# Moving part of the down-projection weight sums from the up-projection loop into the mixer heads, one set per iteration

A Trainium2 kernel in raw Bass, reviewed for correctness before it was run.

## The reference

~~~python
import jax, jax.numpy as jnp
from jax import lax
import numpy as np
D_MODEL = 2048
BATCH = 1
SEQ = 256
DEPTH = 1
CHUNK = 64
D_MIX = D_MODEL
D_MLSTM = D_MIX // 2
MLSTM_HEADS = 4
MLSTM_HEAD_DIM = D_MLSTM // MLSTM_HEADS
D_LRU = D_MIX - D_MLSTM
LRU_BLOCKS = 8
LRU_BLOCK_DIM = D_LRU // LRU_BLOCKS
LRU_CONV = 4
LRU_C = 8.0
D_FF = 5632
FFN_CONV = 3
EPS = 1e-6
PROJ_COLS = 4 * D_MLSTM + 2 * MLSTM_HEADS + 2 * D_LRU
kernel_name = "hymba_mlstm_rglru_convffn"
def rmsnorm(x, g):
    xf = x.astype(jnp.float32)
    r = xf * lax.rsqrt(jnp.mean(xf * xf, axis=-1, keepdims=True) + EPS)
    return (r * g.astype(jnp.float32)).astype(x.dtype)
def causal_dwconv(x, w, b):
    K = w.shape[0]
    S = x.shape[1]
    xp = jnp.pad(x, ((0, 0), (K - 1, 0), (0, 0)))
    out = b + xp[:, 0:S, :] * w[0]
    for j in range(1, K):
        out = out + xp[:, j:j + S, :] * w[j]
    return out
def mlstm_chunkwise(q, k, v, i_pre, f_pre, head_g):
    B, S, H, dh = q.shape
    NC, L = S // CHUNK, CHUNK
    f32 = jnp.float32
    def to_chunks(t):
        t = t.astype(f32).reshape((B, NC, L, H) + t.shape[3:])
        return jnp.moveaxis(t, 3, 1)
    q = to_chunks(q) * (MLSTM_HEAD_DIM ** -0.5)
    k, v = to_chunks(k), to_chunks(v)
    ig = to_chunks(i_pre)
    logf = jax.nn.log_sigmoid(to_chunks(f_pre))
    b = jnp.cumsum(logf, axis=-1)
    b_tot = b[..., -1]
    w_end = b_tot[..., None] - b + ig
    m_loc = jnp.max(w_end, axis=-1)
    e_end = jnp.exp(w_end - m_loc[..., None])
    C_loc = jnp.einsum('bhcl,bhclk,bhclv->bhckv', e_end, k, v)
    n_loc = jnp.einsum('bhcl,bhclk->bhck', e_end, k)
    def step(carry, inp):
        C, n, m = carry
        bt, ml, Cl, nl = inp
        m_new = jnp.maximum(bt + m, ml)
        a = jnp.exp(bt + m - m_new)
        c = jnp.exp(ml - m_new)
        C_new = a[..., None, None] * C + c[..., None, None] * Cl
        n_new = a[..., None] * n + c[..., None] * nl
        return (C_new, n_new, m_new), (C, n, m)
    init = (jnp.zeros((B, H, dh, dh), f32), jnp.zeros((B, H, dh), f32), jnp.zeros((B, H), f32))
    xs = (jnp.moveaxis(b_tot, 2, 0), jnp.moveaxis(m_loc, 2, 0),
          jnp.moveaxis(C_loc, 2, 0), jnp.moveaxis(n_loc, 2, 0))
    _, (C_prev, n_prev, m_prev) = lax.scan(step, init, xs)
    C_prev = jnp.moveaxis(C_prev, 0, 2)
    n_prev = jnp.moveaxis(n_prev, 0, 2)
    m_prev = jnp.moveaxis(m_prev, 0, 2)
    causal = jnp.tril(jnp.ones((L, L), dtype=bool))
    D = b[..., :, None] - b[..., None, :] + ig[..., None, :]
    D = jnp.where(causal, D, -jnp.inf)
    m_inter = b + m_prev[..., None]
    m_t = jnp.maximum(m_inter, jnp.max(D, axis=-1))
    Wqk = jnp.einsum('bhctk,bhcsk->bhcts', q, k) * jnp.exp(D - m_t[..., None])
    e_inter = jnp.exp(m_inter - m_t)
    num = (jnp.einsum('bhcts,bhcsv->bhctv', Wqk, v)
           + e_inter[..., None] * jnp.einsum('bhctk,bhckv->bhctv', q, C_prev))
    den = jnp.sum(Wqk, axis=-1) + e_inter * jnp.einsum('bhctk,bhck->bhct', q, n_prev)
    h = num / jnp.maximum(jnp.abs(den), jnp.exp(-m_t))[..., None]
    h = h * lax.rsqrt(jnp.mean(h * h, axis=-1, keepdims=True) + EPS)
    h = h * head_g.astype(f32)[None, :, None, None, :]
    return jnp.moveaxis(h, 1, 3).reshape(B, S, H * dh)
def rglru(x_r, conv_w, conv_b, wa, ba, wx, bx, lam):
    B, S, _ = x_r.shape
    f32 = jnp.float32
    xc = causal_dwconv(x_r.astype(f32), conv_w.astype(f32), conv_b.astype(f32))
    xb = xc.reshape(B, S, LRU_BLOCKS, LRU_BLOCK_DIM)
    r = jax.nn.sigmoid(jnp.einsum('bsni,nij->bsnj', xb, wa.astype(f32)).reshape(B, S, D_LRU) + ba)
    i = jax.nn.sigmoid(jnp.einsum('bsni,nij->bsnj', xb, wx.astype(f32)).reshape(B, S, D_LRU) + bx)
    log_a = -LRU_C * r * jax.nn.softplus(-lam.astype(f32))
    a = jnp.exp(log_a)
    u = jnp.sqrt(-jnp.expm1(2.0 * log_a)) * (i * xc)
    def combine(e1, e2):
        a1, b1 = e1
        a2, b2 = e2
        return a1 * a2, a2 * b1 + b2
    _, h = lax.associative_scan(combine, (a, u), axis=1)
    return h
def setup_inputs(seed: int = 0) -> dict:
    key = jax.random.key(seed)
    ks = jax.random.split(key, 24)
    f32 = jnp.float32
    def nrm(k, shape, scale):
        return jax.random.normal(k, shape, f32) * scale
    x = jax.random.normal(ks[0], (BATCH, SEQ, D_MODEL), f32)
    norm_mix_g = 1.0 + nrm(ks[1], (DEPTH, D_MODEL), 0.02)
    w_in = nrm(ks[2], (DEPTH, D_MODEL, PROJ_COLS), D_MODEL ** -0.5)
    i_bias = nrm(ks[3], (DEPTH, MLSTM_HEADS), 0.1)
    f_bias = jnp.linspace(3.0, 6.0, MLSTM_HEADS, dtype=f32)[None, :] + nrm(ks[4], (DEPTH, MLSTM_HEADS), 0.1)
    b_gate_m = jnp.concatenate([i_bias, f_bias], axis=-1)
    mlstm_norm_g = 1.0 + nrm(ks[5], (DEPTH, MLSTM_HEADS, MLSTM_HEAD_DIM), 0.02)
    lru_conv_w = nrm(ks[6], (DEPTH, LRU_CONV, D_LRU), LRU_CONV ** -0.5)
    lru_conv_b = nrm(ks[7], (DEPTH, D_LRU), 0.01)
    lru_wa = nrm(ks[8], (DEPTH, LRU_BLOCKS, LRU_BLOCK_DIM, LRU_BLOCK_DIM), LRU_BLOCK_DIM ** -0.5)
    lru_ba = nrm(ks[9], (DEPTH, D_LRU), 0.01)
    lru_wx = nrm(ks[10], (DEPTH, LRU_BLOCKS, LRU_BLOCK_DIM, LRU_BLOCK_DIM), LRU_BLOCK_DIM ** -0.5)
    lru_bx = nrm(ks[11], (DEPTH, D_LRU), 0.01)
    u = jax.random.uniform(ks[12], (DEPTH, D_LRU), f32, 0.9, 0.999)
    a_base = u ** (1.0 / LRU_C)
    lru_lambda = jnp.log(a_base) - jnp.log1p(-a_base)
    w_out = nrm(ks[13], (DEPTH, D_MIX, D_MODEL), D_MIX ** -0.5)
    norm_ffn_g = 1.0 + nrm(ks[14], (DEPTH, D_MODEL), 0.02)
    w_up = nrm(ks[15], (DEPTH, D_MODEL, 2 * D_FF), D_MODEL ** -0.5)
    ffn_conv_w = nrm(ks[16], (DEPTH, FFN_CONV, D_FF), FFN_CONV ** -0.5)
    ffn_conv_b = nrm(ks[17], (DEPTH, D_FF), 0.01)
    w_down = nrm(ks[18], (DEPTH, D_FF, D_MODEL), D_FF ** -0.5)
    norm_final_g = 1.0 + nrm(ks[19], (D_MODEL,), 0.02)
    return {"x": x, "norm_mix_g": norm_mix_g, "w_in": w_in, "b_gate_m": b_gate_m,
            "mlstm_norm_g": mlstm_norm_g, "lru_conv_w": lru_conv_w, "lru_conv_b": lru_conv_b,
            "lru_wa": lru_wa, "lru_ba": lru_ba, "lru_wx": lru_wx, "lru_bx": lru_bx,
            "lru_lambda": lru_lambda, "w_out": w_out, "norm_ffn_g": norm_ffn_g, "w_up": w_up,
            "ffn_conv_w": ffn_conv_w, "ffn_conv_b": ffn_conv_b, "w_down": w_down,
            "norm_final_g": norm_final_g}
def reference(x, norm_mix_g, w_in, b_gate_m, mlstm_norm_g, lru_conv_w, lru_conv_b,
              lru_wa, lru_ba, lru_wx, lru_bx, lru_lambda, w_out, norm_ffn_g, w_up,
              ffn_conv_w, ffn_conv_b, w_down, norm_final_g):
    B, S, _ = x.shape
    H, dh = MLSTM_HEADS, MLSTM_HEAD_DIM
    split_at = [D_MLSTM, 2 * D_MLSTM, 3 * D_MLSTM, 4 * D_MLSTM,
                4 * D_MLSTM + 2 * H, 4 * D_MLSTM + 2 * H + D_LRU]
    for l in range(DEPTH):
        n1 = rmsnorm(x, norm_mix_g[l])
        proj = n1 @ w_in[l]
        q, k, v, o_pre, if_pre, x_r, g_r = jnp.split(proj, split_at, axis=-1)
        if_pre = if_pre.astype(jnp.float32) + b_gate_m[l].astype(jnp.float32)
        i_pre, f_pre = if_pre[..., :H], if_pre[..., H:]
        h_m = mlstm_chunkwise(q.reshape(B, S, H, dh), k.reshape(B, S, H, dh),
                              v.reshape(B, S, H, dh), i_pre, f_pre, mlstm_norm_g[l])
        h_m = jax.nn.sigmoid(o_pre.astype(jnp.float32)) * h_m
        h_r = rglru(x_r, lru_conv_w[l], lru_conv_b[l], lru_wa[l], lru_ba[l],
                    lru_wx[l], lru_bx[l], lru_lambda[l])
        h_r = h_r * jax.nn.gelu(g_r.astype(jnp.float32))
        mix = jnp.concatenate([h_m, h_r], axis=-1).astype(x.dtype)
        x = x + mix @ w_out[l]
        n2 = rmsnorm(x, norm_ffn_g[l])
        gate, up = jnp.split(n2 @ w_up[l], 2, axis=-1)
        gate = causal_dwconv(gate, ffn_conv_w[l], ffn_conv_b[l])
        x = x + (jax.nn.silu(gate) * up) @ w_down[l]
    return rmsnorm(x, norm_final_g)
_drawn_inputs = setup_inputs
def setup_inputs(seed=0):
    import zlib
    import numpy as np
    out = dict(_drawn_inputs(seed))
    spreads = {}
    factors = {'norm_mix_g': 3.001,
     'mlstm_norm_g': 18.877,
     'lru_conv_b': 3.18,
     'lru_ba': 39.115,
     'lru_bx': 29.799,
     'norm_ffn_g': 3.978,
     'ffn_conv_b': 24.074,
     'norm_final_g': 8.469}
    for name, (base, spread) in spreads.items():
        noise = np.random.default_rng([zlib.crc32(name.encode()), seed]).standard_normal(out[name].shape)
        drawn = base * np.exp(spread * noise) if base else spread * noise
        out[name] = __import__('jax').numpy.asarray(drawn.astype(out[name].dtype))
    for name, factor in factors.items():
        out[name] = (out[name] * factor).astype(out[name].dtype)
    return out
~~~

## The kernel before

This version passed the check below.

Parts that the change does not touch are left out, as marked.

~~~python
from contextlib import ExitStack
import concourse.bass as bass
from concourse import mybir
F32 = mybir.dt.float32
F32R = mybir.dt.float32r
ALU = mybir.AluOpType
ACT = mybir.ActivationFunctionType
P = 128
D = 2048
S = 256
KT = D // P
ROWS = S // P
H = 4
DH = 256
D_M = H * DH
D_L = D - D_M
LBLK = D_L // P
TAPS = 4
D_FF = 5632
FT = D_FF // P
FTAPS = 3
EPS = 1e-6
LRU_C = 8.0
RING = 4
CH = 4
COLS = 256
WROW = COLS + 4 * 4
HALF = CH * COLS
BANK = 512
MIX_GROUPS = 6
OUT_BODIES = KT // RING
UP_ITERS = D_FF // COLS
RUNS, RUN_PAIRS = 4, 3
PAIRS = RUNS * RUN_PAIRS
RUN_TILES = RING + 2 * RUN_PAIRS
RUN_ITERS = RUN_TILES // 2
PAIR_SLOTS = 4
RUN_SLOTS = RING + PAIR_SLOTS * RUN_PAIRS
ACT_SLOTS = FT + 2 * PAIRS
DOWN_BODIES = (FT - 2 * PAIRS) // RING
UP_UNITS = 2 * RING * (UP_ITERS - 1)
SUMS_AT = [1 + (UP_UNITS - 9) * t // (2 * PAIRS - 1) for t in range(2 * PAIRS)]
SUMS_STORE = 6
G_MIX = 0
G_OUT = G_MIX + H * MIX_GROUPS
G_UP = G_OUT + 2 * OUT_BODIES
G_DOWN = G_UP + 2 * UP_ITERS
G_END = G_DOWN + 2 * DOWN_BODIES
NOT_BANKED = 2 * OUT_BODIES
FREE_AT_START = 2
B11, B22, B21, T1, T3, T2, T4 = 0, 1, 2, 4, 5, 6, 7
PLAIN, SUMS = 3, 4
S_WEIGHTS = 8
A21, A11, A22, A12, S1, S3, S2, S4 = range(8)
A_COLS = 7 * P
S_PARTS, T_SUMS, S_STEPS, S_LOADS = 4, 3, 2, 32
S_BANKS = 4
BANK_A, BANK_C, BANK_D, BANK_E = range(S_BANKS)
PAR_GMIX = 0
PAR_GFFN = PAR_GMIX + KT
PAR_HEAD = PAR_GFFN + KT
PAR_LRU = PAR_HEAD + 2 * H
LRU_PAR = 8
PAR_FFN = PAR_LRU + LBLK * LRU_PAR
FFN_PAR = 4
PAR_GATE = PAR_FFN + FT * FFN_PAR
NPAR = PAR_GATE + 1
F_ROW = 32
C_ID, C_TRI = 0, P
NCONST = 2 * P
SSQ, BASE, STD, C_EPS, RSTD, WARM, C_TINY, SSQ_LAST = 0, 4, 6, 8, 10, 12, 13, 14
PIECES = [[(0, HALF), (HALF, D)], [(0, HALF), (HALF, HALF + BANK), (HALF + BANK, D)]]
Y_PIECES = [(0, COLS), (COLS, HALF), (HALF, HALF + COLS), (HALF + COLS, D)]
X_PIECES = [[(0, BANK), (BANK, D)], [(0, BANK), (BANK, BANK + 768), (BANK + 768, D)]]
WARM_UP, KEEP_WARM = 6, 2
TINY = 1e-34
FLOOR_LN = 47.0
# ... lines 78 to 85 left out
def hybrid_block(nc, x, w_in, w_out, w_up, w_down, wa, wx, gate_w, par_in, const_in, gfin_in, out):
    with ExitStack() as ctx:
        def sem(name):
            return ctx.enter_context(nc.semaphore(name))
        def sb(name, shape, dt=F32, where=ctx):
            return where.enter_context(nc.sbuf_tensor(name, shape, dt))
# ... lines 92 to 165 left out
        sums_dram = nc.dram_tensor("sums", [RUNS * 2 * RUN_PAIRS, P, SUMS * BANK], F32, kind="Internal").ap()
        rows_dram = nc.dram_tensor("rows", [H, S], F32, kind="Internal").ap()
        ps = ctx.enter_context(nc.psum_tensor("ps", [P, 8, BANK], F32))
        B_SC, B_R, B_PV, B_DEN = 4, 5, 6, 7
        H_DEN, H_EPS, H_SSQ, H_STD, H_RSTD = range(5)
        B_I = B_SC
# ... lines 172 to 214 left out
        E2 = Steps(pe_step, E1.end(H), "row0_0 " + early + "row0_1 row1_1 " + late + "rB")
        A2 = Steps(act_step, A1.end(H), "warm sq0_0 sq1_0 " + early + "sq0_1 sq1_1 sq1_2 " + late + "std0 std1")
        V2 = Steps(dve_step, V1.end(H), "out0_0 out1_0 " + early + "base out0_1 out1_1 out1_2 base1 fpad " + late + rows)
        A3 = Steps(act_step, A2.end(), "silu")
        V3 = Steps(dve_step, V2.end(), "fr c0_0 c1_0 c0_1 c1_1 c0_2 c1_2 act")
        L3 = Steps(pool_step, L1.end(H), "fs_r")
        ED = Steps(pe_step, E2.end(), "row0_0 row0_1 row1_1")
        A4 = Steps(act_step, A3.end(UP_ITERS), "copy0 warm sq0_0 sq1_0 copy1 sq0_1 std0 y0_0 y0_1 sq1_1 sq1_2 std1 y1_0 y1_1")
        of_pairs = " ".join(f"{name}{{0}}" for name in ("xa", "u", "xu", "z", "xz", "xd")) + " "
        V4 = Steps(dve_step, V3.end(UP_ITERS), of_pairs.format(0) + "out0_0 out1_0 " + of_pairs.format(1) + "base out0_1 rstd0 y0_2 y0_3 out1_1 out1_2 base1 rstd1 y1_2 y1_3")
        L4 = Steps(pool_step, L3.end(UP_ITERS), "xg0 xg1")
        def at_start(run):
            return isinstance(run, int) and run == 0
        def place_of(i):
            return i % 2
        def nth_there(half, run, i):
            return (run + half * RUNS) * ((RUN_PAIRS + 1 - place_of(i)) // 2) + i // 2
        def nth_pair(half, run, i):
            return run * RUN_PAIRS + (half * PAIRS + i)
        raw_flat = raw[:].rearrange("p s n -> p (s n)")
        pair_raw = s_raw[:], raw_flat
        pair_w = s_w[:], w[:].rearrange("p s c a n -> p (s c a n)").rearrange("p (m a n) -> p m a n", m=S_WEIGHTS, a=2)
        pair_act = s_act[:], aT[:].rearrange("p s a n -> p (s a n)").rearrange("p (a n) -> p a n", a=2)
        def pair_source(run, i):
            first = run * RUN_SLOTS + (RING + PAIR_SLOTS * i)
            return act[:, bass.ds(first, PAIR_SLOTS), :].rearrange("p k n -> p (k n)")[:, P:P + A_COLS]
        def first_place(k):
            bank = (4, 5, 6, 2)[k] if k < CH else (7, 3, 4, 5, 6, 7)[k // 2 - 2]
            return ps[:, bank, 0:S] if k < CH else ps[:, bank, k % 2 * S:(k % 2 + 1) * S]
        def last_in_bank(k):
            return k if k < CH else k | 1
        def freed(n):
            return n + (1 + FREE_AT_START)
        def after(eng, steps, name, i=0):
            eng.wait_ge(steps.sem, steps.after(name, i))
# ... lines 250 to 259 left out
        def _(sp):
            x_rows = x.rearrange("a (r p) d -> p (a r) d", p=P)
            def load_x(first, last, landed):
                sp.dma_start(xres[:, :, first:last], x_rows[:, :, first:last]).then_inc(landed, 16)
            def load_first(s, c, landed):
                sp.dma_start(raw[:, s, c * COLS:c * COLS + BANK].rearrange("p (c n) -> p c n", c=CH // 2),
                             in_v[s, :, c:c + CH // 2, COL_V:COL_V + COLS]).then_inc(landed, 16)
            def load(group, s, src, dst):
                sp.wait_ge(lo_ready, group * RING + s + 1)
                sp.dma_start(dst, src).then_inc(raw_landed[s], 16)
            in_v = w_in.rearrange("(s c p) n -> s p c n", c=CH, p=P)
            up_v = w_up.rearrange("(s c p) n -> s p c n", c=CH, p=P)
            def load_group(group, view, col, behind=None):
                for s in range(RING):
                    load(group, s, view[s, :, :, bass.ds(col, COLS)],
                         raw[:, s, :].rearrange("p (c n) -> p c n", c=CH))
                    if behind:
                        behind(s)
            def load_body(group, weights, first, half, pair_before=None):
                rows = weights.rearrange("(k p) n -> p k n", p=P)
                for s in range(RING):
                    src, dst = rows[:, bass.ds(first + s, 1), half * HALF:(half + 1) * HALF], raw[:, s, :].rearrange("p (b n) -> p b n", b=1)
                    if pair_before is None:
                        load(group, s, src, dst)
                    else:
                        sp.wait_ge(s_lo_ready, pair_before * S_PARTS + (1 if s < 2 else S_PARTS))
                        sp.dma_start(dst, src).then_inc(raw_landed[s], 16)
            down_rows = w_down.rearrange("(k p) n -> k p n", p=P)
            def load_for_sums(t, row):
                run, q = divmod(t, 2 * RUN_PAIRS)
                half, i = divmod(q, RUN_PAIRS)
                k = run * RUN_TILES + (RING + 2 * i) + row
                if t:
                    sp.wait_ge(t_summed, T_SUMS * (t - 1) + (T_SUMS if row else 1))
                sp.dma_start(s_raw[:, row * HALF:(row + 1) * HALF], down_rows[k, :, half * HALF:(half + 1) * HALF]).then_inc(t_raw_landed, 16)
            def store_sums(t, part):
                sp.wait_ge(t_summed, T_SUMS * t + (T_SUMS if part else 1))
                sp.dma_start(sums_dram[t, :, part * HALF:(part + 1) * HALF], s_raw[:, (2 + part) * HALF:(3 + part) * HALF]).then_inc(t_stored, 16)
            def load_pair(half, run, i):
                place, p = place_of(i), nth_pair(half, run, i)
                cols = half * HALF
                k = run * RUN_TILES + (RING + 2 * i)
                dst = pair_raw[place]
                upper = down_rows[bass.ds(k, 1), :, cols + BANK:cols + HALF].rearrange("k p n -> p (k n)")
                lower = down_rows[bass.ds(k + 1, 1), :, cols:cols + HALF].rearrange("k p n -> p (k n)")
                sums = sums_dram[bass.ds(run * (2 * RUN_PAIRS) + (half * RUN_PAIRS + i), 1)].rearrange("t p n -> p (t n)")
                if i == 1:
                    g = run + (G_DOWN + half * DOWN_BODIES)
                    sp.wait_ge(lo_ready, g * RING + (RING + 2))
                elif i:
                    sp.wait_ge(s_lo_ready, p * S_PARTS + (1 - 2 * S_PARTS))
                elif half or not at_start(run):
                    sp.wait_ge(s_lo_ready, p * S_PARTS + (1 - S_PARTS))
                sp.dma_start(dst[:, 0:BANK], upper).then_inc(plain_landed[place], 16)
                sp.dma_start(dst[:, BANK:BANK + HALF], lower).then_inc(plain_landed[place], 16)
                if i == 1:
                    sp.wait_ge(lo_ready, g * RING + 2 * RING)
                elif i:
                    sp.wait_ge(s_lo_ready, p * S_PARTS - S_PARTS)
                elif half or not at_start(run):
                    sp.wait_ge(s_lo_ready, p * S_PARTS)
                sp.dma_start(dst[:, 2 * HALF:4 * HALF], sums).then_inc(sums_landed[place], 16)
            COL_Q, COL_K, COL_V, COL_O, COL_XR, COL_GR = 0, D_M, 2 * D_M, 3 * D_M, 4 * D_M + 2 * H, 4 * D_M + 2 * H + D_L
            wa_v = wa.rearrange("(i b) k j -> i k b j", b=2)
            wx_v = wx.rearrange("(i b) k j -> i k b j", b=2)
            def load_head(i, last):
                g0 = i * MIX_GROUPS + 3
                for g, col in enumerate((COL_O, COL_XR, COL_GR)):
                    load_group(g0 + g, in_v, i * COLS + col)
                    if g == 0:
                        sp.wait_ge(pe_step, E1.after("lru", i - 1))
                        for n, view in enumerate((wa_v, wx_v)):
                            sp.dma_start(lru_w[:, :, n, :], view[bass.ds(i, 1)].rearrange("i k b j -> k (i b) j")).then_inc(lru_w_landed, 16)
                if not last:
                    for g, col in enumerate((COL_V, COL_Q, COL_K)):
                        load_group(g0 + 3 + g, in_v, i * COLS + (col + COLS))
            load_x(0, COLS, x_first_landed)
            sp.wait_ge(lo_ready, RING)
            load_first(0, 0, w_first_landed[0])
            load_x(COLS, BANK, x_landed[0])
            load_first(0, CH // 2, raw_landed[0])
            for s in range(1, RING):
                load_x(s * BANK, (s + 1) * BANK, x_landed[s])
                load_first(s, 0, w_first_landed[s])
                load_first(s, CH // 2, raw_landed[s])
            load_group(1, in_v, COL_Q)
            load_group(2, in_v, COL_K)
            with sp.Fori(0, H - 1) as i:
                load_head(i, False)
            load_head(H - 1, True)
            for half in range(2):
                with sp.Fori(0, OUT_BODIES) as b:
                    load_body(b + (G_OUT + half * OUT_BODIES), w_out, b * RING, half)
            def load_up(j, g, behind=None):
                load_group(j * 2 + (G_UP + g), up_v, j * COLS + g * D_FF, behind)
            for g in range(2):
                load_up(0, g)
            after(sp, A2, "std1")
            for j in range(1, UP_ITERS):
                for g in range(2):
                    def sums_of(s, unit=(2 * (j - 1) + g) * RING):
                        here = unit + s
                        for part in range(2):
                            if here + 1 - part in SUMS_AT:
                                load_for_sums(SUMS_AT.index(here + 1 - part), part)
                            if here - SUMS_STORE - part in SUMS_AT:
                                store_sums(SUMS_AT.index(here - SUMS_STORE - part), part)
                    load_up(j, g, sums_of)
            load_body(G_DOWN, w_down, 0, 0)
            sp.wait_ge(t_stored, 32 * 2 * PAIRS)
            def load_pairs(half, run):
                for i in range(RUN_PAIRS):
                    load_pair(half, run, i)
            for half in range(2):
                g0 = G_DOWN + half * DOWN_BODIES
                load_pairs(half, 0)
                with sp.Fori(1, RUNS) as run:
                    load_body(run + g0, w_down, run * RUN_TILES, half, nth_pair(half, run, -2))
                    load_pairs(half, run)
                load_body(g0 + RUNS, w_down, RUNS * RUN_TILES, half, nth_pair(half, RUNS, -2))
                for b in range(RUNS + 1, DOWN_BODIES):
                    load_body(g0 + b, w_down, FT + (b - DOWN_BODIES) * RING, half)
                if half == 0:
                    load_body(g0 + DOWN_BODIES, w_down, 0, 1)
            for r in range(ROWS):
                for steps, c in ((V4, 2), (A4, 0), (V4, 3), (A4, 1)):
                    if (r, c) != (1, 1):
                        after(sp, steps, f"y{r}_{c}")
                        store(sp, r, c)
            sp.wait_ge(stored, 16 * ROWS * len(Y_PIECES))
        @block.scalar
        def _(act_e):
# ... lines 392 to 394 left out
            def round_units(group, slots=range(RING), empty=False):
                for s in slots:
# ... lines 397 to 399 left out
                    act_fn(w[:, s, :, 0, :], raw[:, s, :].rearrange("p (c n) -> p c n", c=CH)).then_inc(hi_ready, 1)
            def round_tiles(src, first, slots=range(RING)):
                for s in slots:
                    act_fn(aT[:, s, 0, :], src[:, bass.ds(first + s, 1), :].rearrange("p a n -> p (a n)")).then_inc(a_hi_ready, 1)
            def copy_half(group, pair, dst):
                act_e.wait_ge(unit_used, group * RING + 2 * RING)
                act_fn(dst, ps[:, 2 * pair:2 * pair + 2, 0:COLS]).then_inc(half_copied, 1)
            def squares(A, r, n, V=None):
                if V:
# ... lines 409 to 566 left out
            head(H - 1, True)
            def prepare_body(src, group, first, pair_before=None):
                for s in range(RING):
                    if pair_before is not None:
                        act_e.wait_ge(s_used, pair_before * S_STEPS + (1 if s < 2 else S_STEPS))
                    round_units(group, [s])
                    if pair_before is not None:
                        act_e.wait_ge(s_used, pair_before * S_STEPS + S_STEPS)
                    round_tiles(src, first, [s])
            def pair_hi(half, run, i):
# ... lines 577 to 586 left out
                else:
                    act_e.wait_ge(unit_used, G_DOWN * RING + RING)
                act_fn(dst[:, 0:PLAIN, 0, :], src[:, 0:PLAIN * BANK].rearrange("p (m n) -> p m n", m=PLAIN)).then_inc(s_hi_ready, 1)
                if i == 1:
                    act_e.wait_ge(unit_used, g * RING + 2 * RING)
# ... lines 592 to 597 left out
                for m in (T1, T2):
                    act_fn(dst[:, m:m + 2, 0, :], src[:, m * BANK:(m + 2) * BANK].rearrange("p (m n) -> p m n", m=2)).then_inc(s_hi_ready, 1)
            def pairs_copy(half):
                act_e.wait_ge(s_used, S_STEPS * PAIRS * (half + 1))
                did(act_fn(s_out[:], ps[:, S_BANKS * half + BANK_A, :]), A4, f"copy{half}")
            def down():
                for half in range(2):
                    g0 = G_DOWN + half * DOWN_BODIES
                    def run_of_pairs(run):
                        for i in range(RUN_PAIRS):
                            pair_hi(half, run, i)
                        if half == 1 and at_start(run):
                            warm_sqrt(A4)
                            for r in range(ROWS):
                                squares(A4, r, 0, V4)
                        prepare_body(act, run + (g0 + 1), run * RUN_SLOTS + RUN_SLOTS, nth_pair(half, run, RUN_PAIRS - 2))
                    run_of_pairs(0)
                    with act_e.Fori(1, RUNS) as run:
                        run_of_pairs(run)
                    pairs_copy(half)
                    for b in range(RUNS + 1, DOWN_BODIES):
                        prepare_body(act, g0 + b, ACT_SLOTS + (b - DOWN_BODIES) * RING)
                    if half == 0:
                        prepare_body(act, g0 + DOWN_BODIES, 0)
            after(act_e, V1, "mixl", H - 1)
            for b in range(2, OUT_BODIES):
                prepare_body(mixT, G_OUT + b, b * RING)
            for b in range(OUT_BODIES):
                prepare_body(mixT, G_OUT + OUT_BODIES + b, b * RING)
                if b == 1:
                    warm_sqrt(A2)
                    for r in range(ROWS):
                        squares(A2, r, 0, V2)
                if b == 2:
                    for bank in range(4):
                        transposed_hi(A2, E2, PAR_GFFN, bank)
            round_units(G_UP, [0])
            squares(A2, 0, 1, V2)
            round_units(G_UP, [1, 2])
            squares(A2, 1, 1, V2)
            round_units(G_UP, [3])
# ... lines 639 to 648 left out
            gate_post(G_UP, 0)
            with act_e.Fori(0, UP_ITERS - 1) as j:
                round_units(j * 2 + (G_UP + 2))
                act_e.wait_ge(dve_step, V3.after("act", j - 1))
# ... lines 653 to 671 left out
        def _(dve):
            v = nc.vector
            def split_units(group, slots=range(RING)):
                for s in slots:
                    dve.wait_ge(hi_ready, group * RING + s + 1)
                    v.tensor_tensor(w[:, s, :, 1, :], raw[:, s, :].rearrange("p (c n) -> p c n", c=CH),
                                    w[:, s, :, 0, :], ALU.subtract).then_inc(lo_ready, 1)
            def split_tiles(src, first, count, slots=range(RING)):
                for s in slots:
                    dve.wait_ge(a_hi_ready, count + s + 1)
                    v.tensor_tensor(aT[:, s, 1, :], src[:, bass.ds(first + s, 1), :].rearrange("p a n -> p (a n)"),
                                    aT[:, s, 0, :], ALU.subtract).then_inc(a_lo_ready, 1)
            def add_half(n, pair, dst):
                dve.wait_ge(half_copied, n + 1)
                v.tensor_tensor(dst, ps[:, 2 * pair:2 * pair + 2, COLS:2 * COLS], dst, ALU.add).then_inc(group_free, 1)
            def norm_base(A, V):
                after(dve, A, "sq1_0")
# ... lines 689 to 731 left out
            def first_lo(s, c, n, ready):
                tiles = slice(s * CH + c, s * CH + c + n)
                v.tensor_tensor(w0[:, tiles, 1, 0:COLS], raw[:, s, c * COLS:(c + n) * COLS].rearrange("p (c n) -> p c n", c=n),
                                w0[:, tiles, 0, 0:COLS], ALU.subtract).then_inc(ready, 1)
            dve.wait_ge(gain_landed, 16)
            for c in range(CH // 2):
# ... lines 738 to 809 left out
            did(v.tensor_scalar(neg[:, 1, :], neg[:, 1, :], FLOOR_LN, None, ALU.min), V0, "neg_clip")
            split_units(2, range(2, RING))
            add_half(1, 1, qT[:])
            after(dve, A0, "lam_ln")
            after(dve, V0, "lam_relu")
            did(v.tensor_tensor(lp[:, 3, :], lp[:, 3, :], lp[:, 2, :], ALU.add), V0, "softplus")
# ... lines 816 to 819 left out
                after(dve, E0, f"gcol{r}")
                did(v.tensor_copy(gcol[:, r, :], ps[:, 5 + r, 0:H]), V0, f"gcol{r}")
            after(dve, E0, "fcol")
            did(v.tensor_copy(fcol[:].rearrange("p r h -> p (r h)"), ps[:, B_DEN, 0:ROWS * H]), V0, "fcol")
            v.memset(vN[:, :, DH:DH + 1], 1.0)
            did(v.memset(xr[:, :, 0:TAPS - 1], 0.0), V0, "pads")
            split_units(3)
            add_half(2, 0, kT[:])
            after(dve, V0, "pads")
            def head(i, last):
                g0 = i * MIX_GROUPS + 3
                def lpar(n, k):
                    return par[:, bass.ds(i * (2 * LRU_PAR) + (PAR_LRU + n * LRU_PAR + k), 1)]
                def chain(name):
                    after(dve, V1, name, i)
                dve.wait_ge(bc_landed, 16 * H)
                did(v.tensor_scalar(decay[:, 0:S], bc[:, bass.ds(i, 1), :].rearrange("p a t -> p (a t)"), gcol[:, 0, bass.ds(i, 1)], 0.0, ALU.add, ALU.min), V1, "arg0")
                did(v.tensor_scalar(decay[:, S:S + P], bc[:, bass.ds(i, 1), P:S].rearrange("p a t -> p (a t)"),
                                    gcol[:, 1, bass.ds(i, 1)], 0.0, ALU.add, ALU.min), V1, "arg1")
                split_units(g0 + 1, [0])
                after(dve, L1, "mask", i)
                after(dve, E1, "scores", i)
                did(v.scalar_tensor_tensor(out=pT[:], in0=ps[:, B_SC, 0:3 * P], scalar=DH ** -0.5, in1=decay[:],
                                           op0=ALU.mult, op1=ALU.mult), V1, "pT")
                split_units(g0 + 1, range(1, RING))
                add_half(g0, 1, oT[:])
                after(dve, E1, "pv", i)
                total = ps[:, B_PV:B_PV + ROWS, DH:DH + 1]
                did(v.scalar_tensor_tensor(out=hcol[:, H_DEN], in0=total, scalar=-1.0, in1=fcol[:, :, bass.ds(i, 1)],
                                           op0=ALU.mult, op1=ALU.max), V1, "dneg")
                chain("dneg")
                did(v.tensor_tensor(hcol[:, H_DEN], total, hcol[:, H_DEN], ALU.max), V1, "den")
                chain("den")
                did(v.scalar_tensor_tensor(out=hcol[:, H_EPS], in0=hcol[:, H_DEN], scalar=EPS, in1=hcol[:, H_DEN],
                                           op0=ALU.mult, op1=ALU.mult), V1, "dsq")
                split_units(g0 + 2)
                add_half(g0 + 1, 0, xr[:, :, TAPS - 1:])
                after(dve, A1, "hsq", i)
                chain("dsq")
                did(v.scalar_tensor_tensor(out=hcol[:, H_STD], in0=hcol[:, H_SSQ], scalar=1.0 / DH, in1=hcol[:, H_EPS],
                                           op0=ALU.mult, op1=ALU.add), V1, "hvar")
                dve.wait_ge(group_free, freed(g0 + 1))
                did(v.tensor_tensor(xr[:, :, TAPS - 1:], xr[:, :, TAPS - 1:], rB[:].to_broadcast([P, 2, S]), ALU.mult), V1, "xr_r")
                chain("xr_r")
                for k in range(TAPS):
# ... lines 865 to 867 left out
                    for n in range(2):
                        tap = xr[:, n, k:k + S]
                        if k == 0:
                            did(v.tensor_scalar(xc[:, n, :], tap, lpar(n, k), lpar(n, TAPS), ALU.mult, ALU.add),
                                V1, f"conv{n}_{k}")
                        else:
                            chain(f"conv{n}_{k - 1}")
                            did(v.scalar_tensor_tensor(out=xc[:, n, :], in0=tap, scalar=lpar(n, k), in1=xc[:, n, :],
# ... lines 876 to 925 left out
                if last:
                    second_body(2)
                    second_body(3)
                else:
                    split_units(g0 + 4)
                after(dve, A1, "g_tanh", i)
                did(v.scalar_tensor_tensor(out=gr2[:], in0=gr2[:], scalar=1.0, in1=gr[:], op0=ALU.add, op1=ALU.mult), V1, "gh")
                chain("gh")
                did(v.scalar_tensor_tensor(out=mixT[:, bass.ds(i * 2 + 2 * H, 2), :], in0=gr2[:], scalar=0.5, in1=lruH[:],
                                           op0=ALU.mult, op1=ALU.mult), V1, "mixl")
                if not last:
                    dve.wait_ge(half_copied, g0 + (3 + 1))
                    for r in range(ROWS):
                        ins = v.scalar_tensor_tensor(out=vN[:, r, 0:DH], in0=ps[:, r, COLS:2 * COLS], scalar=small[:, RSTD + r:RSTD + r + 1],
                                                     in1=vN[:, r, 0:DH], op0=ALU.mult, op1=ALU.add)
                    ins.then_inc(group_free, 1)
                    split_units(g0 + 5)
                    add_half(g0 + 4, 1, qT[:])
                    split_units(g0 + 6)
                    add_half(g0 + 5, 0, kT[:])
            with dve.Fori(0, H - 1) as i:
                head(i, False)
            head(H - 1, True)
            def add_residual(V, E, first_group, bodies, r, n):
                half = min(n, 1)
                if r == 0 or n == 1:
                    after(dve, E, f"row{r}_{half}")
                else:
                    dve.wait_ge(unit_used, (first_group + (half + 1) * bodies) * RING + RING)
                lo, hi = PIECES[r][n]
                bank = 4 * (1 - half) + 2 * r + (n == 2)
                if V is V4:
                    after(dve, V, f"xd{half}")
                did(v.tensor_tensor(xres[:, r, lo:hi], ps[:, bank:bank + (hi - lo) // BANK, :].rearrange("p a n -> p (a n)"),
                                    xres[:, r, lo:hi], ALU.add), V, f"out{r}_{n}")
            def split_body(src, group, first, count):
                for s in range(RING):
                    split_units(group, [s])
                    split_tiles(src, first, count, [s])
            def pair_lo(half, run, i):
                place, p = place_of(i), nth_pair(half, run, i)
                src, dst = pair_raw[place], pair_w[place]
                def low(n, out_, in_, hi):
                    dve.wait_ge(s_hi_ready, p * S_PARTS + (n + 1))
                    v.tensor_tensor(out_, in_, hi, ALU.subtract).then_inc(s_lo_ready, 1)
                low(0, dst[:, 0:PLAIN, 1, :], src[:, 0:PLAIN * BANK].rearrange("p (m n) -> p m n", m=PLAIN), dst[:, 0:PLAIN, 0, :])
                low(1, pair_act[place][:, 1, 0:A_COLS], pair_source(run, i), pair_act[place][:, 0, 0:A_COLS])
# ... lines 973 to 1048 left out
            def up_post(n, j, slot):
                add_half(n, 1, fu[:])
                dve.wait_ge(group_free, freed(n))
                after(dve, L3, "fs_r", j)
                did(v.tensor_tensor(act[:, bass.ds(slot, 2), :], fu[:], fs[:], ALU.mult), V3, "act")
            def row_sums(j, run, i):
                slots = act[:, bass.ds(run * RUN_SLOTS + (RING + PAIR_SLOTS * i), PAIR_SLOTS), :].rearrange("p k n -> p (k n)")
                p = run * RUN_PAIRS + i
                def block(n):
                    return slots[:, n * P:(n + 1) * P]
                after(dve, V3, "act", j)
                v.tensor_tensor(block(S1), block(A21), block(A22), ALU.add).then_inc(s_summed, 1)
                v.tensor_tensor(block(S3), block(A21), block(A11), ALU.subtract).then_inc(s_summed, 1)
                dve.wait_ge(s_summed, p * 4 + 1)
                v.tensor_tensor(block(S2), block(S1), block(A11), ALU.subtract).then_inc(s_summed, 1)
                dve.wait_ge(s_summed, p * 4 + 3)
                v.tensor_tensor(block(S4), block(A12), block(S2), ALU.subtract).then_inc(s_summed, 1)
            t_raw, t_out = (s_raw[:, n * 2 * HALF:(n + 1) * 2 * HALF].rearrange("p (m n) -> p m n", m=SUMS) for n in range(2))
            def weight_sums(t, first):
                if first:
                    dve.wait_ge(t_raw_landed, 32 * t + 32)
                    if t:
                        dve.wait_ge(t_stored, 32 * t)
                    v.tensor_tensor(t_out[:, 0:2, :], t_raw[:, 0:1, :].to_broadcast([P, 2, BANK]), t_raw[:, 1:3, :], ALU.subtract).then_inc(t_summed, 1)
                else:
                    dve.wait_ge(t_summed, t * T_SUMS + 1)
                    v.tensor_tensor(t_out[:, 2, :], t_raw[:, 2, :], t_out[:, 0, :], ALU.subtract).then_inc(t_summed, 1)
                    dve.wait_ge(t_summed, t * T_SUMS + 2)
                    v.tensor_tensor(t_out[:, 3, :], t_raw[:, 3, :], t_out[:, 2, :], ALU.subtract).then_inc(t_summed, 1)
            n_up = G_UP - NOT_BANKED
            split_units(G_UP + 1)
            row_scales(V2, E2)
            gate_post(n_up, 0)
            def up(j, slot, split):
                split(0, j * 2 + (G_UP + 2))
                up_post(j * 2 + (n_up + 1), j, slot)
                split(1, j * 2 + (G_UP + 3))
                gate_post(j * 2 + (n_up + 2), j + 1)
            for j in range(UP_ITERS - 1):
                def split_and_sum(n, group, unit=2 * j * RING):
                    for s in range(RING):
                        split_units(group, [s])
                        here = unit + n * RING + s
                        for part in range(2):
                            if here - 1 - part in SUMS_AT:
                                weight_sums(SUMS_AT.index(here - 1 - part), part == 0)
                run, it = divmod(j, RUN_ITERS)
                pair_n = it - RING // 2
                if run == RUNS:
                    up(j, ACT_SLOTS + 2 * (j - UP_ITERS), split_and_sum)
                else:
                    up(j, run * RUN_SLOTS + (2 * it if pair_n < 0 else RING + PAIR_SLOTS * pair_n), split_and_sum)
                    if pair_n >= 0:
                        row_sums(j, run, pair_n)
            for s in range(RING):
                split_units(G_DOWN, [s])
                split_tiles(act, 0, 2 * KT, [s])
            up_post(n_up + 2 * UP_ITERS - 1, UP_ITERS - 1, ACT_SLOTS - 2)
            down()
            dve.wait_ge(gfin_landed, 16)
            for r in range(ROWS):
                for n in range(1, len(PIECES[r])):
                    add_residual(V4, ED, G_DOWN, DOWN_BODIES, r, n)
                if r == 1:
# ... lines 1113 to 1119 left out
        def _(pool):
# ... lines 1121 to 1126 left out
            for h in range(H):
                pool.dma_start(bc[:, h], rows_dram[h:h + 1].to_broadcast([P, S])).then_inc(bc_landed, 16)
            with pool.Fori(0, H) as i:
                after(pool, V0, "tri1")
# ... lines 1131 to 1135 left out
            with pool.Fori(0, UP_ITERS) as j:
                after(pool, A3, "silu", j)
                did(nc.gpsimd.tensor_tensor(fs[:], fs[:], rB[:].to_broadcast([P, 2, S]), ALU.mult), L3, "fs_r")
            pool.wait_ge(s_used, S_STEPS * (PAIRS + RUN_PAIRS))
            pool.dma_start(gfin, gfin_in.to_broadcast([P, D])).then_inc(gfin_landed, 16)
            pool.wait_ge(gfin_landed, 16)
            pool.wait_ge(s_used, S_STEPS * 2 * PAIRS)
            for r in range(ROWS):
                after(pool, A4, f"sq{r}_0")
                did(nc.gpsimd.tensor_tensor(xn[:, r, 0:HALF], xres[:, r, 0:HALF], gfin[:, 0:HALF], ALU.mult), L4, f"xg{r}")
        @block.tensor
        def _(pe):
# ... lines 1148 to 1172 left out
            def part_of_unit(s, pair, tiles_of_k, rows_out=False, tiles=None):
# ... lines 1174 to 1187 left out
                return ins
            def unit(g, s, pair, rows_out=False, tiles=None):
                pe.wait_ge(lo_ready, g * RING + (s + 1 + RING))
                part_of_unit(s, pair, range(CH), rows_out, tiles).then_inc(unit_used, 1)
# ... lines 1192 to 1201 left out
            def transpose_x(b):
                pe.wait_ge(x_landed[b // 2] if b else x_first_landed, 16)
                if b >= 4:
                    after(pe, V0, f"k{(0, 1, 2, 5)[b - 4]}")
# ... lines 1206 to 1291 left out
            head(H - 1, True)
            def half_unit(first, bodies, count, half, E, b, s, r, opens=False, closes=False):
                bank0 = 4 * (1 - half)
                cut = slice(r * P, (r + 1) * P)
                if r == 0:
                    n_unit = b * RING + s
                    pe.wait_ge(lo_ready, n_unit + ((first + half * bodies) * RING + 1 + RING))
                    pe.wait_ge(a_lo_ready, n_unit + (count + half * bodies * RING + 1))
                last = closes and s == RING - 1
# ... lines 1301 to 1403 left out
_WEIGHTS = ["w_in", "w_out", "w_up", "w_down"]
def kernel(**inputs):
# ... lines 1406 to 1428 left out
    for name, array in arrays.items():
        in_map[f"{name}_dram"] = np.ascontiguousarray(array)
        args.append(nc.dram_tensor(f"{name}_dram", array.shape, F32, kind="ExternalInput").ap())
    y = nc.dram_tensor("y_dram", (1, S, D), F32, kind="ExternalOutput").ap()
# ... lines 1433 to 1436 left out
~~~

## The change

The 24 sets of weight sums for the down projection's pair products were all built during the up loop, on a schedule of fractional positions. This version builds four of them in the mixer, one per head (half 1, run `i`, last pair). It builds the other 20 in the up loop, one whole set per iteration. Each set is loaded into `s_raw`, summed by the vector engine between weight splits and stored to `sums_dram`. New waits keep `s_raw` apart from the norm's squares before and after the mixer.

~~~diff
--- before.py
+++ after.py
@@ -37,11 +37,10 @@
 PAIR_SLOTS = 4
 RUN_SLOTS = RING + PAIR_SLOTS * RUN_PAIRS
 ACT_SLOTS = FT + 2 * PAIRS
 DOWN_BODIES = (FT - 2 * PAIRS) // RING
-UP_UNITS = 2 * RING * (UP_ITERS - 1)
-SUMS_AT = [1 + (UP_UNITS - 9) * t // (2 * PAIRS - 1) for t in range(2 * PAIRS)]
-SUMS_STORE = 6
+MIX_SUMS = 1
+MIX_SETS = MIX_SUMS * (H - 1) + 1
 G_MIX = 0
 G_OUT = G_MIX + H * MIX_GROUPS
 G_UP = G_OUT + 2 * OUT_BODIES
 G_DOWN = G_UP + 2 * UP_ITERS
@@ -230,8 +229,14 @@
         def nth_there(half, run, i):
             return (run + half * RUNS) * ((RUN_PAIRS + 1 - place_of(i)) // 2) + i // 2
         def nth_pair(half, run, i):
             return run * RUN_PAIRS + (half * PAIRS + i)
+        def mixer_pair(i, m):
+            return 1, i, RUN_PAIRS - 1
+        up_pairs = [(half, run, i) for half in range(2) for run in range(RUNS) for i in range(RUN_PAIRS)]
+        for i in range(H):
+            for m in range(MIX_SUMS if i < H - 1 else 1):
+                up_pairs.remove(mixer_pair(i, m))
         raw_flat = raw[:].rearrange("p s n -> p (s n)")
         pair_raw = s_raw[:], raw_flat
         pair_w = s_w[:], w[:].rearrange("p s c a n -> p (s c a n)").rearrange("p (m a n) -> p m a n", m=S_WEIGHTS, a=2)
         pair_act = s_act[:], aT[:].rearrange("p s a n -> p (s a n)").rearrange("p (a n) -> p a n", a=2)
@@ -284,26 +289,28 @@
                     else:
                         sp.wait_ge(s_lo_ready, pair_before * S_PARTS + (1 if s < 2 else S_PARTS))
                         sp.dma_start(dst, src).then_inc(raw_landed[s], 16)
             down_rows = w_down.rearrange("(k p) n -> k p n", p=P)
-            def load_for_sums(t, row):
-                run, q = divmod(t, 2 * RUN_PAIRS)
-                half, i = divmod(q, RUN_PAIRS)
-                k = run * RUN_TILES + (RING + 2 * i) + row
-                if t:
-                    sp.wait_ge(t_summed, T_SUMS * (t - 1) + (T_SUMS if row else 1))
-                sp.dma_start(s_raw[:, row * HALF:(row + 1) * HALF], down_rows[k, :, half * HALF:(half + 1) * HALF]).then_inc(t_raw_landed, 16)
-            def store_sums(t, part):
-                sp.wait_ge(t_summed, T_SUMS * t + (T_SUMS if part else 1))
-                sp.dma_start(sums_dram[t, :, part * HALF:(part + 1) * HALF], s_raw[:, (2 + part) * HALF:(3 + part) * HALF]).then_inc(t_stored, 16)
+            def sums_place(half, run, i):
+                return run * (2 * RUN_PAIRS) + (half * RUN_PAIRS + i)
+            def load_for_sums(half, run, i):
+                k = run * RUN_TILES + (RING + 2 * i)
+                for row in range(2):
+                    src = down_rows[bass.ds(k + row, 1), :, half * HALF:(half + 1) * HALF].rearrange("k p n -> p (k n)")
+                    sp.dma_start(s_raw[:, row * HALF:(row + 1) * HALF], src).then_inc(t_raw_landed, 16)
+            def store_sums(t, half, run, i):
+                dst = [sums_dram[bass.ds(sums_place(half, run, i), 1), :, part * HALF:(part + 1) * HALF].rearrange("t p n -> p (t n)") for part in range(2)]
+                sp.wait_ge(t_summed, t * T_SUMS + T_SUMS)
+                for part in range(2):
+                    sp.dma_start(dst[part], s_raw[:, (2 + part) * HALF:(3 + part) * HALF]).then_inc(t_stored, 16)
             def load_pair(half, run, i):
                 place, p = place_of(i), nth_pair(half, run, i)
                 cols = half * HALF
                 k = run * RUN_TILES + (RING + 2 * i)
                 dst = pair_raw[place]
                 upper = down_rows[bass.ds(k, 1), :, cols + BANK:cols + HALF].rearrange("k p n -> p (k n)")
                 lower = down_rows[bass.ds(k + 1, 1), :, cols:cols + HALF].rearrange("k p n -> p (k n)")
-                sums = sums_dram[bass.ds(run * (2 * RUN_PAIRS) + (half * RUN_PAIRS + i), 1)].rearrange("t p n -> p (t n)")
+                sums = sums_dram[bass.ds(sums_place(half, run, i), 1)].rearrange("t p n -> p (t n)")
                 if i == 1:
                     g = run + (G_DOWN + half * DOWN_BODIES)
                     sp.wait_ge(lo_ready, g * RING + (RING + 2))
                 elif i:
@@ -325,15 +332,19 @@
             def load_head(i, last):
                 g0 = i * MIX_GROUPS + 3
                 for g, col in enumerate((COL_O, COL_XR, COL_GR)):
                     load_group(g0 + g, in_v, i * COLS + col)
+                    if g == 1:
+                        load_for_sums(*mixer_pair(i, 0))
                     if g == 0:
                         sp.wait_ge(pe_step, E1.after("lru", i - 1))
                         for n, view in enumerate((wa_v, wx_v)):
                             sp.dma_start(lru_w[:, :, n, :], view[bass.ds(i, 1)].rearrange("i k b j -> k (i b) j")).then_inc(lru_w_landed, 16)
                 if not last:
                     for g, col in enumerate((COL_V, COL_Q, COL_K)):
                         load_group(g0 + 3 + g, in_v, i * COLS + (col + COLS))
+                        if g == 0:
+                            store_sums(i * MIX_SUMS, *mixer_pair(i, 0))
             load_x(0, COLS, x_first_landed)
             sp.wait_ge(lo_ready, RING)
             load_first(0, 0, w_first_landed[0])
             load_x(COLS, BANK, x_landed[0])
@@ -343,29 +354,33 @@
                 load_first(s, 0, w_first_landed[s])
                 load_first(s, CH // 2, raw_landed[s])
             load_group(1, in_v, COL_Q)
             load_group(2, in_v, COL_K)
+            after(sp, A0, "std1")
             with sp.Fori(0, H - 1) as i:
                 load_head(i, False)
             load_head(H - 1, True)
             for half in range(2):
                 with sp.Fori(0, OUT_BODIES) as b:
                     load_body(b + (G_OUT + half * OUT_BODIES), w_out, b * RING, half)
+                if half == 0:
+                    store_sums(MIX_SETS - 1, *mixer_pair(H - 1, 0))
             def load_up(j, g, behind=None):
                 load_group(j * 2 + (G_UP + g), up_v, j * COLS + g * D_FF, behind)
             for g in range(2):
                 load_up(0, g)
             after(sp, A2, "std1")
             for j in range(1, UP_ITERS):
                 for g in range(2):
-                    def sums_of(s, unit=(2 * (j - 1) + g) * RING):
-                        here = unit + s
-                        for part in range(2):
-                            if here + 1 - part in SUMS_AT:
-                                load_for_sums(SUMS_AT.index(here + 1 - part), part)
-                            if here - SUMS_STORE - part in SUMS_AT:
-                                store_sums(SUMS_AT.index(here - SUMS_STORE - part), part)
+                    def sums_of(s, n=j - 1, first=g == 0):
+                        if first and s == RING - 1:
+                            if 0 < n <= len(up_pairs):
+                                store_sums(MIX_SETS + n - 1, *up_pairs[n - 1])
+                            if n < len(up_pairs):
+                                load_for_sums(*up_pairs[n])
                     load_up(j, g, sums_of)
+            if len(up_pairs) == UP_ITERS - 1:
+                store_sums(2 * PAIRS - 1, *up_pairs[-1])
             load_body(G_DOWN, w_down, 0, 0)
             sp.wait_ge(t_stored, 32 * 2 * PAIRS)
             def load_pairs(half, run):
                 for i in range(RUN_PAIRS):
@@ -625,8 +640,9 @@
             for b in range(OUT_BODIES):
                 prepare_body(mixT, G_OUT + OUT_BODIES + b, b * RING)
                 if b == 1:
                     warm_sqrt(A2)
+                    act_e.wait_ge(t_stored, 32 * MIX_SETS)
                     for r in range(ROWS):
                         squares(A2, r, 0, V2)
                 if b == 2:
                     for bank in range(4):
@@ -825,8 +841,16 @@
             did(v.memset(xr[:, :, 0:TAPS - 1], 0.0), V0, "pads")
             split_units(3)
             add_half(2, 0, kT[:])
             after(dve, V0, "pads")
+            t_raw, t_out = (s_raw[:, n * 2 * HALF:(n + 1) * 2 * HALF].rearrange("p (m n) -> p m n", m=SUMS) for n in range(2))
+            def weight_sum(t, n):
+                if n == 0:
+                    dve.wait_ge(t_raw_landed, t * 32 + 32)
+                    v.tensor_tensor(t_out[:, 0:2, :], t_raw[:, 0:1, :].to_broadcast([P, 2, BANK]), t_raw[:, 1:3, :], ALU.subtract).then_inc(t_summed, 1)
+                else:
+                    dve.wait_ge(t_summed, t * T_SUMS + n)
+                    v.tensor_tensor(t_out[:, n + 1, :], t_raw[:, n + 1, :], t_out[:, 2 * n - 2, :], ALU.subtract).then_inc(t_summed, 1)
             def head(i, last):
                 g0 = i * MIX_GROUPS + 3
                 def lpar(n, k):
                     return par[:, bass.ds(i * (2 * LRU_PAR) + (PAR_LRU + n * LRU_PAR + k), 1)]
@@ -851,9 +875,12 @@
                 did(v.tensor_tensor(hcol[:, H_DEN], total, hcol[:, H_DEN], ALU.max), V1, "den")
                 chain("den")
                 did(v.scalar_tensor_tensor(out=hcol[:, H_EPS], in0=hcol[:, H_DEN], scalar=EPS, in1=hcol[:, H_DEN],
                                            op0=ALU.mult, op1=ALU.mult), V1, "dsq")
-                split_units(g0 + 2)
+                for s in range(RING):
+                    split_units(g0 + 2, [s])
+                    if s < T_SUMS:
+                        weight_sum(i * MIX_SUMS, s)
                 add_half(g0 + 1, 0, xr[:, :, TAPS - 1:])
                 after(dve, A1, "hsq", i)
                 chain("dsq")
                 did(v.scalar_tensor_tensor(out=hcol[:, H_STD], in0=hcol[:, H_SSQ], scalar=1.0 / DH, in1=hcol[:, H_EPS],
@@ -942,8 +969,9 @@
                     split_units(g0 + 5)
                     add_half(g0 + 4, 1, qT[:])
                     split_units(g0 + 6)
                     add_half(g0 + 5, 0, kT[:])
+                    dve.wait_ge(t_stored, i * (32 * MIX_SUMS) + 32)
             with dve.Fori(0, H - 1) as i:
                 head(i, False)
             head(H - 1, True)
             def add_residual(V, E, first_group, bodies, r, n):
@@ -1062,20 +1090,8 @@
                 dve.wait_ge(s_summed, p * 4 + 1)
                 v.tensor_tensor(block(S2), block(S1), block(A11), ALU.subtract).then_inc(s_summed, 1)
                 dve.wait_ge(s_summed, p * 4 + 3)
                 v.tensor_tensor(block(S4), block(A12), block(S2), ALU.subtract).then_inc(s_summed, 1)
-            t_raw, t_out = (s_raw[:, n * 2 * HALF:(n + 1) * 2 * HALF].rearrange("p (m n) -> p m n", m=SUMS) for n in range(2))
-            def weight_sums(t, first):
-                if first:
-                    dve.wait_ge(t_raw_landed, 32 * t + 32)
-                    if t:
-                        dve.wait_ge(t_stored, 32 * t)
-                    v.tensor_tensor(t_out[:, 0:2, :], t_raw[:, 0:1, :].to_broadcast([P, 2, BANK]), t_raw[:, 1:3, :], ALU.subtract).then_inc(t_summed, 1)
-                else:
-                    dve.wait_ge(t_summed, t * T_SUMS + 1)
-                    v.tensor_tensor(t_out[:, 2, :], t_raw[:, 2, :], t_out[:, 0, :], ALU.subtract).then_inc(t_summed, 1)
-                    dve.wait_ge(t_summed, t * T_SUMS + 2)
-                    v.tensor_tensor(t_out[:, 3, :], t_raw[:, 3, :], t_out[:, 2, :], ALU.subtract).then_inc(t_summed, 1)
             n_up = G_UP - NOT_BANKED
             split_units(G_UP + 1)
             row_scales(V2, E2)
             gate_post(n_up, 0)
@@ -1084,15 +1100,16 @@
                 up_post(j * 2 + (n_up + 1), j, slot)
                 split(1, j * 2 + (G_UP + 3))
                 gate_post(j * 2 + (n_up + 2), j + 1)
             for j in range(UP_ITERS - 1):
-                def split_and_sum(n, group, unit=2 * j * RING):
+                def split_and_sum(n, group):
                     for s in range(RING):
                         split_units(group, [s])
-                        here = unit + n * RING + s
-                        for part in range(2):
-                            if here - 1 - part in SUMS_AT:
-                                weight_sums(SUMS_AT.index(here - 1 - part), part == 0)
+                        if n == 1 and s < 2 and j < len(up_pairs):
+                            for m in range(1) if s == 0 else range(1, T_SUMS):
+                                if s == 0:
+                                    dve.wait_ge(t_stored, 32 * (MIX_SETS + j))
+                                weight_sum(MIX_SETS + j, m)
                 run, it = divmod(j, RUN_ITERS)
                 pair_n = it - RING // 2
                 if run == RUNS:
                     up(j, ACT_SLOTS + 2 * (j - UP_ITERS), split_and_sum)
~~~

## The check

The check is the build for the chip, then a run in the instruction-level simulator with its race detector on. The run must end, and the outputs must be finite and agree with the reference within bounds. The ways it can end:

A. it passes
B. a data race: two accesses to the same memory (SBUF, PSUM or DRAM) that nothing orders, a PSUM bank conflict among them
C. a semaphore race: a wait that different increments can meet, or an increment or clear that is not ordered with a wait and can change what the wait sees
D. deadlock or hang: instructions wait on each other for ever, whether the build finds the cycle, the simulator stops, or the run times out
E. NaN or inf turns up in an output or on the way
F. wrong values: finite, but they differ from the reference by more than the check allows
G. a read of memory that was never written or still holds another tile's data, or an access out of bounds
H. the build refuses the kernel: no space, an operand or instruction that the hardware rules do not allow, or a check of the builder such as low-precision accumulation
I. the chip stops the program with an error

## The review, before the run

**Set counts.** `MIX_SETS` is 1*3+1 = 4. `up_pairs` starts with 2*4*3 = 24 entries and loses (1,0,2) to (1,3,2), leaving 20. Set numbers run 0–3 in the heads and 4–23 in the up loop. With `UP_ITERS` = 22, the sync engine's `n` runs 0..20. It loads for n = 0..19 and stores set 4+n-1 for n = 1..20. The trailing `if len(up_pairs) == UP_ITERS - 1` is 20 == 21 and is rightly skipped. `t_stored` ends at 24*32 = 768, which is exactly `32 * 2 * PAIRS`.

**Increments of `t_summed`.** Each set gives three. In a head they come at s = 0, 1, 2. In the up loop, s = 0 gives m = 0 and s = 1 gives m = 1, 2. The index `2 * n - 2` gives 0 and 2, the same operands as before. Each dependent subtract waits for `t * T_SUMS + n`. The Trainium skill's VectorE page says program order alone does not make such a read safe.

**Raw half of `s_raw`.** Set t+1 is loaded only after `store_sums(t)` has waited for `t * T_SUMS + T_SUMS`, so all reads of set t are done. Two DMAs share `t_raw_landed`, but the wait is for the full 32t+32 and no later load can be in flight. The Trainium skill's DMA page warns about early completions from a later transfer, and that case cannot arise here.

**Output half of `s_raw`.** In the heads, `dve.wait_ge(t_stored, i * (32 * MIX_SUMS) + 32)` ends heads 0–2, before the next head writes. In the up loop the wait is `32 * (MIX_SETS + j)`; j = 0 needs 128, which includes the last head's store.

**Progress in the heads.** `load_for_sums` follows `load_group(g0+1)`, which needs group g0 split; that happened before the head's sums. The first sum follows unit (g0+2, 0), whose load is issued later than the sum's load. The store follows `load_group(g0+3)`, which needs (g0+2, 3) split, so all three sums have been issued. The end-of-head wait cannot block that store.

**Progress in the up loop.** At j = n+1 the sync engine stores and loads after slot 3 of group G_UP+2j, which needs (G_UP+2j-1, 3) split. That is the previous vector iteration, whose sums came at slots 0 and 1. The new sums come after the split of (G_UP+2j+1, 0), which loads later still. There is no cycle.

**New start wait.** `after(sp, A0, "std1")` precedes the load of group 3. The vector engine runs `neg_clip`, which by its meaning needs both row scales, before splitting (2,2). The old order therefore already needed `std1` before the last two loads of group 3. A hang is unlikely, though the scalar order is hidden.

**Second norm.** The scalar engine waits for `32 * MIX_SETS` = 128 before its squares. The fourth store is issued before the second half of `w_out` is loaded, and body 1 of that half has already been prepared. The later up-loop loads still follow `after(sp, A2, "std1")`.

**Addresses.** `sums_place` is shared by store and load: run*6 + half*3 + i. The mixer writes 5, 11, 17, 23, and no up pair repeats one. Dynamic slices use the same one-row rearrangement as `load_pair`. Every block is written before it is read. The arithmetic is unchanged.

**Down phase.** The first `load_pair` overwrites `s_raw` only after the 768 wait and the last `t_summed` wait.

**Least trusted place.** This is whatever shares `s_raw`'s memory. It is now live through the heads, and its allocation and the scalar head (the output of `hsq`, for example) are not shown. Uses from the first phase are closed by the `std1` wait, by `lo_ready`, and by `E1.after("lru", i - 1)` before the first load. The two added guards cover the squares on both sides. A hidden use inside a head would be a data race.

Chances: A 78, B 9, C 2, D 5, E 0, F 2, G 1, H 3, I 0.

Forecast: A

## The result

The version passed the check. It also gave the right result on a Trainium2 chip.

## An earlier try

An earlier version of this change deadlocked:

~~~text
DeadlockException: Deadlock detected!
simulate(): machine quiescent with 5 timeline(s) still parked — deadlock:
  core 0 I-1881: parked on SemWait { wait: SyncWait { sync_type: semaphore, id: 120, ant_name: Some("raw_landed0"), wait_mode: sem_ge_imm, wait_value: Some(448), wait_reg: None }, receive_overhead_ns: 4 }
  core 0 I-3349: parked on SemWait { wait: SyncWait { sync_type: semaphore, id: 132, ant_name: Some("t_stored"), wait_mode: sem_ge_imm, wait_value: Some(128), wait_reg: None }, receive_overhead_ns: 11 }
  core 0 I-5050: parked on SemWait { wait: SyncWait { sync_type: semaphore, id: 144, ant_name: Some("dve_step"), wait_mode: sem_ge_imm, wait_value: Some(201), wait_reg: None }, receive_overhead_ns: 8 }
  core 0 I-6243: parked on SemWait { wait: SyncWait { sync_type: semaphore, id: 125, ant_name: Some("lo_ready"), wait_mode: sem_ge_reg, wait_value: None, wait_reg: Some("PE_tmp_6239") }, receive_overhead_ns: 12 }
  core 0 I-8085: parked on SemWait { wait: SyncWait { sync_type: semaphore, id: 125, ant_name: Some("lo_ready"), wait_mode: sem_ge_reg, wait_value: None, wait_reg: Some("SP_tmp_396") }, receive_overhead_ns: 0 }
  Core 0: DVE waits for SP, SP waits for DVE.
[cut]
~~~

From that version to this one:

~~~diff
--- before.py
+++ after.py
@@ -964,19 +964,19 @@
                     dve.wait_ge(half_copied, g0 + (3 + 1))
                     for r in range(ROWS):
                         ins = v.scalar_tensor_tensor(out=vN[:, r, 0:DH], in0=ps[:, r, COLS:2 * COLS], scalar=small[:, RSTD + r:RSTD + r + 1],
                                                      in1=vN[:, r, 0:DH], op0=ALU.mult, op1=ALU.add)
                     ins.then_inc(group_free, 1)
                     split_units(g0 + 5)
                     add_half(g0 + 4, 1, qT[:])
                     split_units(g0 + 6)
                     add_half(g0 + 5, 0, kT[:])
-                dve.wait_ge(t_stored, i * (32 * MIX_SUMS) + 32)
+                    dve.wait_ge(t_stored, i * (32 * MIX_SUMS) + 32)
             with dve.Fori(0, H - 1) as i:
                 head(i, False)
             head(H - 1, True)
             def add_residual(V, E, first_group, bodies, r, n):
                 half = min(n, 1)
                 if r == 0 or n == 1:
                     after(dve, E, f"row{r}_{half}")
                 else:
                     dve.wait_ge(unit_used, (first_group + (half + 1) * bodies) * RING + RING)
~~~

## Why

The check passed. The earlier try shows which place was the tightest: the wait for a finished store at the end of each head.

**The end-of-head wait.** A head writes its sums into the output half of `s_raw`, and the sync engine stores them. The next head must not overwrite that half while the store reads it. `dve.wait_ge(t_stored, i * (32 * MIX_SUMS) + 32)` orders the two.

In heads 0–2 the store follows `load_group(g0 + 3, ...)`. Its last slot needs unit (g0+2, 3) split, which the vector engine does earlier in the same head. The store is therefore reachable before the wait.

The last head is different, because its store comes only after the whole first `sp.Fori(0, OUT_BODIES)`. In the earlier try the wait stood outside `if not last:`, so at i = 3 it asked for 3*32+32 = 128.

**The cycle, in code order.**

- The tool shows a wait for `raw_landed0` at 448 = 28*16. Slot 0 lands once per group, so this is group 27, which is body 3 of the first half (`G_OUT` = 24). The line that waits is left out, but this count fits the scalar engine's `prepare_body` for b = 3.
- The sync engine is parked on `lo_ready` with a register value. Loading slot 0 of group 27 needs 27*4+1 = 109, which is unit (26, 0) split.
- The scalar engine rounds group 26 only after `after(act_e, V1, "mixl", H - 1)`. The vector engine's split of it must then come after `mixl`, and so after the wait that ended the last head.
- The vector engine waits for `t_stored` 128. Its fourth part comes from `store_sums(MIX_SETS - 1, ...)`, which stands after the loop in which the sync engine is parked.

So the vector engine waits for a later store, and the sync engine waits for a later split. The tool says the same: "DVE waits for SP, SP waits for DVE." Indenting the wait by one level breaks the cycle.

**What replaces it after head 3.** Two waits ask for the same 128 where the store is reachable. `act_e.wait_ge(t_stored, 32 * MIX_SETS)` follows b = 1 of the second half, whose loads come after the store. In the up loop, `dve.wait_ge(t_stored, 32 * (MIX_SETS + j))` asks for 128 at j = 0, before set 4 is written.

**The raw half.** Each `load_for_sums` but the first comes after the previous set's `store_sums`. That waits for `t * T_SUMS + T_SUMS`, so all three subtracts have finished. Issued before that wait, the load would lose this explicit order behind the subtracts (not run).

**The up loop.** Set 4+n is loaded at sync trip j = n+1, after slot 3 of group G_UP+2j. That slot needs (G_UP+2j-1, 3) split, which is one vector trip earlier for n > 0. The sums wait behind unit (G_UP+2j+1, 0), which is loaded later. The wait for the store therefore cannot hold back the split that the store needs.

**Totals.** Four sets plus twenty give 24*32 = 768 on `t_stored`, the value awaited before the down phase reads `sums_dram`.

**Not settled.** The allocation of `s_raw` and the target of `squares` are left out. That the `std1` waits and the scalar wait keep the squares and the sums apart is inferred, and no run without them is shown.

## On a chip

The simulator run shows one timing of the DMAs. On a chip, the Trainium skill's "DMA: Bandwidth & Descriptors" page says only the full count shows that data has landed, and every new wait on `t_raw_landed` and `t_stored` asks for the full 32 per set. The stated chip run gave the right result; nothing shown says how often it was run.

## The review in hindsight

The forecast was right. The deciding steps were two placements. The review noted that the end-of-head wait "ends heads 0–2", and it placed the fourth store "before the second half of `w_out` is loaded". The earlier try deadlocked on exactly this difference between the last head and the others. The review did not say what the same wait would do in the last head, so the importance of that indentation stays implicit there.

One step rests on lines that are left out. The review counts `E1.after("lru", i - 1)` among the things that close early uses of `s_raw`. In the shown code that wait guards the reload of `lru_w`, and for i = 0 it names trip -1. Nothing shown ties it to `s_raw`. The new `after(sp, A0, "std1")` plausibly does the job too, and the review also names it.

## What to carry to other kernels

When a wait for a finished store is added at the end of a loop body, find the store for every trip, above all for a peeled last trip. If that store stands behind loads which need work the waiter does after the wait, the kernel deadlocks, as the earlier try did. Put the wait before the buffer is next written, on the engine that writes it, and check in code order that the other engine can reach the store without the waiter's later work.
